# A change to a kernel

A Trainium2 kernel in raw Bass. Each change is traced through the code before it is run; then its result is given, and at the end why.

## The inputs

From the reference program:

~~~python
D_MODEL = 1024
BATCH = 1
SEQ = 512
DEPTH = 2
CTX_LEN = 256
GRID_W = 64
D_MIX = D_MODEL
ML_HEADS = 4
ML_DV = D_MIX // (2 * ML_HEADS)
ML_DK = ML_DV // 2
ML_CHUNK = 64
CONV_W = 5
NA_HEADS = 8
NA_DH = (D_MIX - ML_HEADS * ML_DV) // NA_HEADS
NA_WIN_H = 8
NA_WIN_W = 16
NA_QB = 16
NA_BAND_W = 2 * NA_WIN_W
ROPE_BASE = 10000.0
PEER_HEADS = 8
PEER_NKEYS = 128
PEER_EXPERTS = PEER_NKEYS * PEER_NKEYS
PEER_TOPK = 16
PEER_DKEY = 256
PEER_TB = 128
N_MOD = 6
ML_QK_W = 2 * ML_HEADS * ML_DK
ML_V_W = ML_HEADS * ML_DV
ML_G_W = 4 * ML_HEADS
NA_W = NA_HEADS * NA_DH
D_IN = ML_QK_W + 2 * ML_V_W + ML_G_W + 3 * NA_W
DEEPNORM_ALPHA = (2.0 * DEPTH) ** 0.25
DEEPNORM_BETA = (8.0 * DEPTH) ** -0.25
LN_EPS = 1e-5
kernel_name = 'hybrid_mlstm_natten_peer_dit'
_drawn_inputs = setup_inputs
def setup_inputs(seed: int = 0) -> dict:
    key = jax.random.key(seed)
    ks = jax.random.split(key, 20)
    f32 = jnp.float32
    def nrm(k, shape, scale):
        return scale * jax.random.normal(k, shape, f32)
    L = DEPTH
    gate_base = jnp.repeat(jnp.array([0.0, 3.0, 0.0, 3.0], f32), ML_HEADS)
    return {
        'x': nrm(ks[0], (BATCH, SEQ, D_MODEL), 1.0),
        'c': nrm(ks[1], (BATCH, D_MODEL), 1.0),
        'ctx': nrm(ks[2], (BATCH, CTX_LEN, D_MODEL), 1.0),
        'c_ctx': nrm(ks[3], (D_MODEL,), 1.0),
        'ada_w': nrm(ks[4], (L, D_MODEL, N_MOD * D_MODEL), D_MODEL ** -0.5),
        'ada_b': nrm(ks[5], (L, N_MOD * D_MODEL), 0.02),
        'w_in': nrm(ks[6], (L, D_MODEL, D_IN), D_MODEL ** -0.5),
        'b_gate': gate_base + nrm(ks[7], (L, ML_G_W), 0.1),
        'conv_w': nrm(ks[8], (L, CONV_W, ML_QK_W), CONV_W ** -0.5),
        'ml_norm_w': 1.0 + nrm(ks[9], (L, ML_V_W), 0.1),
        'na_rpb': nrm(ks[10], (L, NA_HEADS, 2 * NA_WIN_H - 1, 2 * NA_WIN_W - 1), 0.1),
        'w_out': nrm(ks[11], (L, D_MIX, D_MODEL), DEEPNORM_BETA * D_MIX ** -0.5),
        'ln1_w': 1.0 + nrm(ks[12], (L, D_MODEL), 0.1),
        'ln1_b': nrm(ks[13], (L, D_MODEL), 0.02),
        'peer_wq': nrm(ks[14], (L, D_MODEL, PEER_HEADS * PEER_DKEY), D_MODEL ** -0.5),
        'peer_keys': nrm(ks[15], (L, PEER_HEADS, 2, PEER_NKEYS, PEER_DKEY // 2), (PEER_DKEY // 2) ** -0.5),
        'peer_up': nrm(ks[16], (L, PEER_EXPERTS, D_MODEL), D_MODEL ** -0.5),
        'peer_down': nrm(ks[17], (L, PEER_EXPERTS, D_MODEL), DEEPNORM_BETA),
        'ln2_w': 1.0 + nrm(ks[18], (L, D_MODEL), 0.1),
        'ln2_b': nrm(ks[19], (L, D_MODEL), 0.02),
    }
def setup_inputs(seed=0):
    import zlib
    import numpy as np
    out = dict(_drawn_inputs(seed))
    spreads = {}
    factors = {'na_rpb': 4.967}
    for name, (base, spread) in spreads.items():
        noise = np.random.default_rng([zlib.crc32(name.encode()), seed]).standard_normal(out[name].shape)
        drawn = base * np.exp(spread * noise) if base else spread * noise
        out[name] = jnp.asarray(drawn.astype(out[name].dtype))
    for name, factor in factors.items():
        out[name] = (out[name] * factor).astype(out[name].dtype)
    return out
~~~

## The kernel

This version passes the check below. Parts that the changes do not touch are left out, as marked.

~~~python
import itertools
from contextlib import ExitStack
import numpy as np
import concourse.bass as bass
from concourse import mybir
F32 = mybir.dt.float32
U32 = mybir.dt.uint32
BF16 = mybir.dt.bfloat16
ALU = mybir.AluOpType
ACT = mybir.ActivationFunctionType
AX = mybir.AxisListType
P = 128
D = 1024
KD = D // P
L = 2
CTX, SEQ = 256, 512
NT, NCT = (CTX + SEQ) // P, CTX // P
T = CTX + SEQ
GRID_W = 64
ROWS = SEQ // GRID_W
MLH, DV, DK = 4, 128, 64
# ... lines 22 to 55 left out
C_ID, C_ROT, C_TRI, C_IOTA, C_KEEP, C_MASK, C_COS, C_SIN, C_END = 0, 128, 256, 512, 528, 528, 1552, 2064, 2576
def shape_constants():
# ... lines 58 to 65 left out
    c[:, C_TRI:C_TRI + P] = np.where(p[:, None] <= p[None, :], 0.0, MASKED)
    c[:, C_TRI + P:C_TRI + 2 * P] = np.where(p[:, None] >= p[None, :], 0.0, MASKED)
# ... lines 68 to 80 left out
class Chain:
    def __init__(self, eng, sem, token=None):
        self.eng, self.sem, self.token, self.n = eng, sem, token, 0
# ... lines 84 to 88 left out
    def restart(self):
        self.eng.sem_inc(self.token, 1)
        self.eng.sem_clear(self.sem)
        self.n = 0
def proj_jobs(l):
    jobs = []
    if l:
        jobs += [("T", k, "c", "va"[k % 2]) for k in range(KD)]
        for g in range(2):
            jobs += [("G", g, "x", "a"), ("G", g, "c", "a")]
        jobs += [("M", 2, "c", "a"), ("M", 3, "c", "a")] + [("V", t, "c", "va"[t % 2]) for t in range(NCT)]
        jobs += [("R", 0, "x", "v"), ("R", 1, "x", "v"), ("K", 0, "c", "a"), ("K", 1, "c", "a"),
                 ("X", 0, "x", "v"), ("K", 2, "c", "a"), ("R", 2, "x", "v"), ("K", 3, "c", "a"), ("R", 3, "x", "v")]
    else:
        for k in range(KD):
            jobs += [("T", k, "x", "v"), ("T", k, "c", "a")]
        for g in range(2):
            jobs += [("G", g, "x", "a"), ("G", g, "c", "a")]
        def ml(c):
            return [("M", c, "x", "a"), ("M", c, "c", "a")]
        jobs += ml(0) + ml(1) + [("X", 0, "x", "v")] + ml(2) + [("R", 0, "x", "v")] + ml(3) + [("R", 1, "x", "v")]
        for kind in "QK":
            for c in range(4):
                jobs += [(kind, c, "x", "va"[c % 2]), (kind, c, "c", "av"[c % 2])]
                if kind == "Q" and c < 2:
                    jobs.append(("R", 2 + c, "x", "v"))
        for t in range(NT):
            jobs.append(("V", t, "x", "va"[t % 2]))
        for t in range(NT):
            jobs.append(("O", t, "x", "a"))
    for t in range(NCT) if l else list(range(NCT, NT)) + list(range(NCT)):
        jobs.append(("B", t, "x", "va"[t % 2]))
    return jobs
# ... lines 122 to 125 left out
def before_mixing(l):
    return "R" if l else "O"
# ... lines 128 to 158 left out
    at, kept = {}, {}
# ... lines 160 to 176 left out
N_BLK = 21 * P
def at_f(i, j):
    return OFF_F[i] + (j - i) * P
def at_b(i, j):
    if i < NCT:
        return OFF_B[i] + ((j - NCT) * P if j >= NCT else 4 * P + j * P)
    return OFF_B[i] + (j - NCT) * P
# ... lines 184 to 192 left out
FOLDS = 4 * PH
FOLD_AT = (1, 3, 5, 7)
FOLD_EVAC_AT = (3, 5, 7, 9)
LATE_KEY_AT = 11
def attention_pairs(l):
# ... lines 198 to 203 stand in the diff
def turn_items(l):
    pairs, tiles, items = len(attention_pairs(l)), NT - (0 if l < L - 1 else NCT), []
    for p in range(pairs + 1):
        if p >= 1:
            items += [("job", 2 * (p - 1)), ("job", 2 * (p - 1) + 1)]
        if mlstm_tile_at(p, 2, tiles) is not None:
            items.append(("tile", mlstm_tile_at(p, 2, tiles)))
    return items
BAND_DMAS = NBAND * (P // BAND)
def last_job(jobs, kind):
    return max(n for n, j in enumerate(jobs) if j[0] == kind) + 1
# ... lines 215 to 230 left out
def build(nc, xin, cT, consts, ada_w, ada_b, w_in, wg, bg, convw, ml_norm_w, bias, w_out, ln1, wqT, keysT,
          updown, ln2, mod_d, negm_d, out):
    with ExitStack() as ctx:
# ... lines 234 to 236 left out
        CN = sb("CN", [P, C_KEEP])
# ... lines 238 to 243 left out
        ARENA_W = 46176
        arena = sb("arena", [P, ARENA_W])
        ident = CN[:, C_ID:C_ID + P]
        rot = CN[:, C_ROT:C_ROT + P]
        iota = CN[:, C_IOTA:C_IOTA + TOPK]
        class Region:
            def __init__(self, at=0):
                self.at = at
            def __call__(self, *shape):
                n = int(np.prod(shape))
                v = arena[:, self.at:self.at + n]
# ... lines 255 to 275 left out
        vml = r(NT, MLH, DV + 1)
# ... lines 277 to 279 left out
        mixer_top = r.at
        r = Region(mixer_top)
# ... lines 282 to 290 left out
        proj_top = max(r.at, wtok_at + KD * 512 + 2 * N_BLK)
# ... lines 292 to 298 left out
        assert r.at <= vml_at + NT * MLH * (DV + 1)
# ... lines 300 to 310 left out
        assert vband_at + KD * SEQ + SLICES * 512 <= vml_at + NCT * MLH * (DV + 1)
        r = Region(mixer_top)
# ... lines 313 to 315 left out
        assert r.at + T <= mixer_top + KD * T and lines_end + T <= wtok_at + 2 * KD * 512
        r = Region(wtok_at + KD * 512 + 2 * N_BLK)
# ... lines 318 to 342 left out
        r = Region(mixer_top)
        mixT = r(NT, KD, P)
        mixT_end = r.at
        assert 2 * N_BLK <= mixT_end - mixer_top
        H = r(NT, 512)
        stat = r(NT * MLH, 2)
        rstd = r(NT * MLH)
# ... lines 350 to 352 left out
        nwrow = r(512)
        heads_top = r.at
        late_negm = Region(ARENA_W - 2 * T)(2, T)
        negm = [Region(mixT_end)(2, T), late_negm, r(2, T), late_negm]
        assert r.at <= wtok_at + KD * 512 and 2 * T <= NT * 512
# ... lines 358 to 366 stand in the diff
        no_bias = r(CTX)
        probT = [r(512) for _ in range(JOB_SLOTS - 1)] + [Region(ARENA_W - 512)(512)]
        nmax = r(JOB_SLOTS)
        rsum = r(JOB_SLOTS)
        rinv = r(JOB_SLOTS)
        vlat_at = ARENA_W - 512 - ADA_GROUP - (NT - NCT) * 512
        assert vlat_at >= wd_at + 2 * N_BLK + 2 * 4 * LOC
        masks = Region(max(r.at, vlat_at + (NT - NCT) * 512))(NBAND, LOC)
        assert max(r.at, vlat_at + (NT - NCT) * 512) + NBAND * LOC <= ARENA_W - 2 * T
        def bias_row(half, head):
            at = biasb_at + (half * 4 + head) * LOC
            return arena[:, at:at + 2 * (no_bias_at - at)].rearrange("p (s n) -> p s n", s=2)[:, :, 0:LOC]
# ... lines 379 to 388 left out
        assert r.at <= mixer_top
# ... lines 390 to 392 left out
        assert vml_at + NCT * MLH * (DV + 1) <= ahead_scores_at and ahead_scores_at + PH * 2 * NKEY <= sigo_at + NCT * 512
# ... lines 394 to 421 left out
        assert r.at <= wd_at + 2 * N_BLK
# ... lines 423 to 443 left out
        ring = ([Region(mixer_top + n * 2 * D)(2 * D) for n in range(MIX_SLOTS)] + [Region(wo_at + n * 2 * D)(2 * D) for n in range(WO_SLOTS)]
# ... lines 445 to 449 left out
        def sem(name):
            if name not in sems:
                sems[name] = ctx.enter_context(nc.semaphore(name))
            return sems[name]
        barrier = sem("stage_barrier")
        bar_n = {}
        def meet(e, who):
            bar_n[who] = bar_n.get(who, 0) + 1
            e.drain()
            e.sem_inc(barrier, 1)
            e.wait_ge(barrier, 5 * bar_n[who])
            e.sem_inc(sem("stage_passed"), 1)
# ... lines 462 to 474 left out
        def _(e):
# ... lines 476 to 480 left out
            e.dma_start(CN[:], consts[:, 0:C_KEEP]).then_inc(sem("const_loaded"), 16)
# ... lines 482 to 485 left out
            for l in range(L):
                jobs = proj_jobs(l)
# ... lines 488 to 516 left out
                for n, (kind, c) in enumerate(order):
                    col = {"M": COL_ML, "Q": COL_NQ, "K": COL_NK}[kind] + c * P
                    if n >= 3:
                        e.wait_ge(sem("mixer.proj_mm"), chunk_end(jobs, order[n - 3]))
                    e.dma_start(wch[:, n % 3], wv[:, :, col:col + P]).then_inc(sem(f"mixer.wch_loaded{n % 3}"), 16)
                    if l and n == 2:
                        e.dma_start(wv1, wv[:, :, COL_V:COL_V + 512]).then_inc(sem("mixer.wtok_loaded0"), 16)
                        e.wait_ge(sem("mixer.proj_mm"), last_job(jobs, "G"))
# ... lines 525 to 531 left out
                if l == 0:
                    e.wait_ge(sem("mixer.proj_mm"), last_job(jobs, "X"))
                    load_tok(1)
                    e.wait_ge(sem("mixer.proj_mm"), last_job(jobs, "V"))
                    load_tok(2)
                def load_negm(h):
                    for d in range(2):
                        e.dma_start(negm[h][:, d, :], negm_d[l, d, h:h + 1, :].to_broadcast([P, T])).then_inc(sem(f"mixer.negm_loaded{h % 2}"), 16)
                e.wait_ge(sem("mixer.proj_mm"), last_job(jobs, "K"))
# ... lines 541 to 544 left out
                else:
                    e.wait_ge(sem("mixer.rope_done"), 4)
# ... lines 547 to 554 left out
                for h in range(2, MLH):
# ... lines 556 to 558 left out
                for n in range(2 * NBAND):
                    if n == 2:
                        e.wait_ge(sem("mixer.num_ready"), MLH * (NT - (0 if l < L - 1 else NCT)))
# ... lines 562 to 564 left out
                    e.dma_start(biasb[:, n % 2], bias[l, n // 2][:, 4 * (n % 2):4 * (n % 2) + 4, :]).then_inc(sem(f"mixer.bias_loaded{n % 2}"), 16)
# ... lines 566 to 599 left out
        def _(e):
# ... lines 601 to 626 left out
            for l in range(L):
                q_ctx = l < L - 1
                t0 = 0 if q_ctx else NCT
                jobs = proj_jobs(l)
                count = {"v": 0, "a": 0}
                freed = []
                def head_scores(h, i):
                    m, o = h * NT + i, (h % 2) * DK
                    if m == 0:
                        for w in "va":
                            e.wait_ge(sem(f"mixer.proj_evac_{w}"), sum(j[3] == w for j in jobs[:first_job(jobs, "B")]))
                        e.wait_ge(sem("mixer.rope_done"), 4)
                        e.wait_ge(sem("mixer.silu_ctx"), 4 if q_ctx else 2)
# ... lines 640 to 643 left out
                    if i < NCT and q_ctx:
# ... lines 645 to 648 left out
                for n, (kind, i, part, ev) in enumerate(jobs):
# ... lines 650 to 661 left out
                    if kind == "T":
                        tiles = range(NCT, NT) if part == "x" else range(NCT)
                        for a, t in enumerate(tiles):
# ... lines 665 to 702 left out
                    mm.then_inc(sem("mixer.proj_mm"), 1)
# ... lines 704 to 714 left out
                def head_sums(h, j):
                    m = h * (NT - t0) + j - t0
                    if j == t0:
                        e.wait_ge(sem("mixer.w_ready"), (h + 1) * NT)
                    if m >= 4 and m % 2 == 0:
                        e.wait_ge(sem("mixer.h_done"), m - 2)
                    bank = ps[4 + m % 4]
                    for d, src, at in ((0, list(range(j + 1)), at_f), (1, b_sources(j), at_b)):
                        for i in src:
                            mm = e.matmul(bank[:, d * (DV + 1):(d + 1) * (DV + 1)], WD2[h % 2][:, d, at(i, j):at(i, j) + P],
                                          vml[:, i, h, :], start=(i == src[0]), stop=(i == src[-1]))
                    mm.then_inc(sem("mixer.num_ready"), 1)
# ... lines 727 to 739 left out
                for h in range(1, MLH + 1):
                    if h == MLH:
                        e.wait_ge(sem("mixer.w_ready"), MLH * NT)
                        scores(0)
                        scores(1)
# ... lines 745 to 752 stand in the diff
                        kind, i = items[s - 2]
                        e.wait_ge(sem("mixer.pT_ready" if kind == "job" else "mixer.mlT_evac"), i + 1)
                    return ps[4 + s % 2]
                def turn(n):
                    e.wait_ge(sem("mixer.p_ready"), n + 1)
                    if n == 0:
                        e.wait_ge(sem("mixer.bands_placed"), 16 * BAND_DMAS)
                        e.wait_ge(sem("mixer.h_done"), MLH * (NT - t0))
# ... lines 761 to 776 left out
                def turn_mlstm(k):
                    e.wait_ge(sem("mixer.mlout"), k + 1)
                    bank = bank_for(("tile", k))
                    for h in range(MLH):
                        mm = e.transpose(bank[:, h * P:(h + 1) * P], H[:, t0 + k, h * P:(h + 1) * P], ident)
                    mm.then_inc(sem("mixer.mlT"), 1)
                for p in range(len(pairs) + 2):
# ... lines 784 to 790 left out
                    k = mlstm_tile_at(p, 2, NT - t0)
# ... lines 792 to 794 left out
                nt = NT - t0
# ... lines 796 to 829 left out
                def first_scores(h):
                    e.wait_ge(sem("experts.uT_ready"), 1)
                    e.wait_ge(sem("experts.wk_evac"), 4 * (h + 1))
                    if h == LEAD:
                        e.wait_ge(sem("experts.y_read"), nt)
                    key_scores(h, ps[4 + h] if h < LEAD else ps[2])
                for x in range(2 * nt):
# ... lines 837 to 849 left out
                for h in range(1, LEAD + 1):
# ... lines 851 to 853 left out
                    if h == 1:
                        e.wait_ge(sem("experts.y_read"), nt - 1)
                        for k in range(EARLY):
                            weigh(0, 0, k, k == 0)
                e.sem_inc(sem("pe_token"), 1)
                def unit(t, h, key_head, turn=None):
                    un = t * PH + h
                    for k in range(TOPK):
                        if k == TURN_AT and turn is not None:
                            turn_u(turn)
                        if key_head is not None and KEY_AT <= k < KEY_AT + KD:
                            if k == KEY_AT:
                                e.wait_ge(sem("experts.route_read"), un + LEAD + 2)
                                e.sem_inc(sem("pe_token"), 1)
# ... lines 868 to 938 left out
                def tile(t, more):
# ... lines 940 to 942 left out
                    if q_ctx and t >= CTX_AT:
# ... lines 944 to 954 left out
                    if more:
                        e.wait_ge(sem("experts.uT_ready"), t + 2)
                        e.sem_inc(sem("pe_token"), 1)
                    if q_ctx and t == CTX_AT - 1:
# ... lines 959 to 964 left out
                for t in range(nt):
                    tile(t, t + 1 < nt)
        @block.scalar
        def _(e):
# ... lines 969 to 973 left out
            for l in range(L):
                q_ctx = l < L - 1
                t0 = 0 if q_ctx else NCT
                jobs = proj_jobs(l)
                n_conv = [0]
                def silu(c):
# ... lines 980 to 982 left out
                    if q_ctx and c >= 2:
                        e.wait_ge(sem("mixer.rope_done"), c - 1)
                    if q_ctx or c >= 2:
                        e.activation(mlqk[:, c, 0:CTX], cvs_of(l, c)[:, 0:CTX], ACT.Silu).then_inc(sem("mixer.silu_ctx"), 1)
                    e.activation(ysil_of(l, c), cvs_of(l, c)[:, 260:772], ACT.Silu).then_inc(sem("mixer.silu_done"), 1)
                gc = gcol.rearrange("p (a t r) -> p a t r", a=4, t=NT)
                def decays(h, i):
                    m = h * NT + i
                    if m == 0:
                        e.wait_ge(sem("mixer.proj_evac_v"), ordinals(jobs)[first_job(jobs, "X")])
                        e.wait_ge(sem("mixer.proj_mm"), last_job(jobs, before_mixing(l)))
                        e.wait_ge(sem("mixer.rope_done"), 4)
# ... lines 995 to 1004 stand in the diff
                    n = SEQ if i < NCT else (i - NCT) * P
                    if n:
                        ins = e.activation(WD[:, 1, OFF_B[i]:OFF_B[i] + n], nm[:, 1, CTX:CTX + n], ACT.Exp, bias=gb)
                    if q_ctx and 0 < i < NCT:
                        ins = e.activation(WD[:, 1, OFF_B[i] + SEQ:OFF_B[i] + SEQ + i * P], nm[:, 1, 0:i * P], ACT.Exp, bias=gb)
                    ins.then_inc(sem("mixer.decay_ready"), 1)
                def gates_exp():
                    eF, eB = gate_lines[l][2:4]
                    e.wait_ge(sem("mixer.negm_ready"), 2)
                    ch.link(e.activation(eF, eF, ACT.Exp, scale=-1.0))
                    e.activation(eB, eB, ACT.Exp, scale=-1.0).then_inc(sem("mixer.gates_done"), 1)
                done = 0
                for n, (kind, i, part, ev) in enumerate(jobs):
# ... lines 1018 to 1026 left out
                    if kind in "VO" and l == 0:
                        e.wait_ge(sem("mixer.rope_done"), 4)
                    e.wait_ge(sem("mixer.proj_mm"), n + 1)
                    if kind == "T":
                        cnd = 1 if part == "x" else 0
                        ins = e.activation(u_cols(l, i, tc.start, tc.stop), bank[:, 0:width], ACT.Identity, scale=mod_scalar(l, SC1, i, cnd),
                                           bias=mod_scalar(l, SH1, i, cnd))
                    elif kind == "G":
# ... lines 1035 to 1037 left out
                        for s in range(4):
                            ins = e.activation((li, lf)[i][:, tc.start + s * piece:tc.start + (s + 1) * piece], bank[32 * s:32 * s + 8, 0:piece], ACT.Identity, bias=bgs[32 * s:32 * s + 8, i:i + 1])
# ... lines 1040 to 1050 left out
                    elif kind == "V":
                        ins = e.activation(vml[:, i, :, 0:DV], bank[:, :].rearrange("p (h d) -> p h d", h=MLH), ACT.Copy)
# ... lines 1053 to 1060 left out
                    if kind == "G" and i == 1 and part == "c":
                        e.wait_ge(sem("mixer.proj_evac_a"), done)
                        ch.link(e.activation(lnl, lf, ACT.Abs))
                        ch.link(e.activation(lnl, lnl, ACT.Exp, scale=-1.0))
                        e.activation(lnl, lnl, ACT.Ln, bias=1.0).then_inc(sem("mixer.ln_done"), 1)
# ... lines 1066 to 1086 left out
                for h in range(1, MLH):
# ... lines 1088 to 1099 left out
                def exponent(n):
# ... lines 1101 to 1105 left out
                    e.activation(prob[:, s, a0:512], ps[s][:, a0:512], ACT.Exp, bias=nmax[:, s:s + 1], scale=1.0 if a0 else -1.0,
# ... lines 1107 to 1109 left out
                e.wait_ge(sem("mixer.h_done"), MLH * (NT - t0))
                e.wait_ge(sem("eps_set"), 1)
                e.activation(rstd[:, t0 * MLH:], stat[:, t0 * MLH:, 1], ACT.Sqrt, bias=epsc[:, 0:1]).then_inc(sem("mixer.hsd"), 1)
                for p in range(len(pairs) + 1):
# ... lines 1114 to 1119 left out
                    k = mlstm_tile_at(p, 2, NT - t0)
                    if k is not None:
                        t = t0 + k
                        e.wait_ge(sem("mixer.mlT"), k + 1)
                        bank = ps[4 + items.index(("tile", k)) % 2]
                        e.activation(mixT[:, mix_at(l, t), 0:MLH, :], bank.rearrange("p (h t) -> p h t", h=MLH), ACT.Copy).then_inc(sem("mixer.mlT_evac"), 1)
                meet(e, "act")
                nt = NT - t0
                def root_first(m):
                    e.wait_ge(sem("experts.var1"), m + 1)
                    e.activation(sd[:, 0:1], mv[:, 1:2], ACT.Sqrt, bias=epsc[:, 0:1]).then_inc(sem("experts.sd1"), 1)
# ... lines 1131 to 1134 left out
                def keep_uT(t):
                    e.wait_ge(sem("experts.uT_mm"), t + 1)
                    e.sem_inc(sem("act_token"), 1)
                    e.wait_ge(sem("experts.key_mm"), t * PH)
                    e.sem_inc(sem("act_token"), 1)
# ... lines 1140 to 1142 left out
                def gate_exp(un, slot):
                    e.wait_ge(sem("experts.route_done"), un + 1)
                    e.sem_inc(sem("act_token"), 1)
                    e.activation(gate_all[:, bass.ds(slot * TOPK, TOPK)], gate_all[:, bass.ds(slot * TOPK, TOPK)], ACT.Exp).then_inc(sem("experts.gexp"), 1)
                def root(t):
                    e.wait_ge(sem("experts.var2"), t + 1)
                    e.sem_inc(sem("act_token"), 1)
                    e.activation(sd2[:, 0:1], mv2[:, 1:2], ACT.Sqrt, bias=epsc[:, 0:1]).then_inc(sem("experts.sd2"), 1)
# ... lines 1151 to 1162 left out
                def keep_x(k):
                    e.wait_ge(sem("ahead.turned"), k + 1)
                    e.activation(uTx[:, k, :], ps[4 + k % 2][:], ACT.Identity, scale=mod_scalar(l + 1, SC1, k, 1),
                                 bias=mod_scalar(l + 1, SH1, k, 1)).then_inc(sem("ahead.u_kept"), 1)
                def keep_piece(x, a):
# ... lines 1168 to 1173 left out
                    elif SECTIONS[x] == COL_V:
                        e.wait_ge(sem("experts.route_read"), (CTX_AT + 1) * PH + VML_SCORES + 1)
                        ins = e.activation(vml[:, NCT + a, :, 0:DV], bank.rearrange("p (h d) -> p h d", h=MLH), ACT.Copy)
# ... lines 1177 to 1222 left out
                def tile(t, more):
                    first, last = t == 0, PH - 1
                    turned = t + 1 if more else None
                    if q_ctx and t >= CTX_AT:
# ... lines 1227 to 1238 left out
                    if q_ctx and t == CTX_AT - 1:
                        for h in range(PH - LEAD - 1, PH):
                            unit(t, h, True, h - LEAD, ahead=True)
                    elif not q_ctx or t < CTX_AT:
# ... lines 1243 to 1246 left out
                    if not first:
                        e.wait_ge(sem("experts.tile_done"), t)
                        e.sem_inc(sem("act_token"), 1)
                    e.wait_ge(sem("experts.slot_done"), (t + 1) * PH * TOPK)
                    e.sem_inc(sem("act_token"), 1)
                    sums = [ps[x] for x in ACCUMULATORS[t % 2]]
                    e.activation(ysb[:, 0:512], sums[0][:], ACT.Copy)
                    if q_ctx and t >= CTX_AT:
# ... lines 1255 to 1261 left out
                    if not more and q_ctx:
# ... lines 1263 to 1272 left out
                for m in range(1, nt - 1):
# ... lines 1274 to 1277 left out
                root_first(nt - 1)
# ... lines 1279 to 1282 left out
                for t in range(nt):
                    tile(t, t + 1 < nt)
        @block.gpsimd
        def _(e):
            e.memset(epsc[:], EPS).then_inc(sem("eps_set"), 1)
            meet(e, "pool")
            for l in range(L):
                q_ctx = l < L - 1
                if l == 0:
                    for group in range(1, ADA_GROUPS):
# ... lines 1293 to 1299 left out
                            if m >= 2:
                                e.wait_ge(sem("adak_mm"), m - 1)
                            e.dma_start(adak[m % 2], ada_w[al, k * P:(k + 1) * P, i * ADA_GROUP:(i + 1) * ADA_GROUP]).then_inc(sem(f"adak_loaded{m % 2}"), 16)
                        if i:
                            e.wait_ge(sem("mod_row"), group + 1)
# ... lines 1305 to 1311 stand in the diff
                    for q in range(4):
# ... lines 1313 to 1320 stand in the diff
                for k in range(TOPK):
                    if k % RING == 0:
                        e.wait_ge(sem("experts.idx_ready"), k // RING + 1)
                    if k < MIX_SLOTS:
                        turned = min(2 * (k + 1) - t0, nt)
                        if turned > 0:
                            e.wait_ge(sem("experts.y_ready"), turned)
                    if k == MIX_SLOTS:
                        e.wait_ge(sem("experts.y_ready"), nt)
# ... lines 1330 to 1334 left out
                with e.Fori(1, nt * PH) as un:
                    for k in range(TOPK):
                        if k % RING == 0:
                            e.wait_ge(sem("experts.idx_ready"), un * 2 + (k // RING + 1))
                            e.sem_inc(sem("pool_token"), 1)
                        e.wait_ge(sem("experts.slot_done"), un * TOPK + (k + 1 - RING))
                        e.sem_inc(sem("pool_token"), 1)
                        gather(k)
        @block.vector
        def _(e):
# ... lines 1345 to 1351 left out
            def ada_row(group, dst, bias_row):
                i = group % ADA_PER_LAYER
                if SC1 // 2 == i or SC2 // 2 == i:
                    one = one_sc1 if SC1 // 2 == i else one_sc2
                    ins = e.scalar_tensor_tensor(out=dst, in0=ps[7][:], scalar=one[:, 0:1], in1=bias_row, op0=ALU.add, op1=ALU.add)
                else:
                    ins = e.tensor_tensor(dst, ps[7][:], bias_row, ALU.add)
# ... lines 1359 to 1367 left out
            for l in range(L):
                q_ctx = l < L - 1
                t0 = 0 if q_ctx else NCT
                jobs = proj_jobs(l)
# ... lines 1372 to 1376 left out
                def conv(c):
                    lo = 0 if (q_ctx or c >= 2) else 260
# ... lines 1379 to 1388 left out
                    for w in range(1, 5):
                        ins = e.scalar_tensor_tensor(out=cvb, in0=raw_of(l, c)[:, lo + w:772 + w], scalar=convs[:, c, w:w + 1], in1=cvb, op0=ALU.mult, op1=ALU.add)
# ... lines 1391 to 1393 left out
                def gates():
# ... lines 1395 to 1398 left out
                    for g, F, nM, back in ((gF, eF, nMf, False), (gB, eB, nMb, True)):
                        parts = [(0, CTX), (CTX, T)] if back else [(0, T)]
                        for what, src, dst in (("sum", lf, F), ("max", g, cum)):
# ... lines 1402 to 1404 left out
                            for a, b in parts:
                                v = [x[:, a:b][:, ::-1] if back else x[:, a:b] for x in (lnl if what == "sum" else src, src, dst)]
                                ops = (ALU.mult, ALU.add) if what == "sum" else (ALU.max, ALU.max)
                                ch.link(e.tensor_tensor_scan(v[2], v[0], v[1], start, *ops))
                                start = dst[:, a:a + 1] if back else None
                        ch.link(e.tensor_tensor(F, F, cum, ALU.add))
# ... lines 1411 to 1425 stand in the diff
                    e.wait_ge(sem("mixer.s_ready"), m + 1)
                    SX, SC = ps[m % 2], ps[2 + m % 2]
                    work = []
                    xs = max(i, NCT)
                    work.append((0, at_f(i, xs), SX, (xs - NCT) * P, (NT - xs) * P))
                    work.append((1, OFF_B[i], SX, 0, SEQ if i < NCT else (i - 1) * P))
                    if i < NCT and q_ctx:
                        work.append((0, at_f(i, i), SC, i * P, (NCT - i) * P))
                        work.append((1, OFF_B[i] + SEQ, SC, 0, (i + 1) * P))
                    for d, wa, S, sa, n in work:
                        ins = e.scalar_tensor_tensor(out=WD[:, d, wa:wa + n], in0=S[:, sa:sa + n], scalar=DK ** -0.5, in1=WD[:, d, wa:wa + n], op0=ALU.mult, op1=ALU.mult)
                    ins.then_inc(sem("mixer.w_ready"), 1)
                for n, (kind, i, part, ev) in enumerate(jobs):
# ... lines 1439 to 1457 left out
                    else:
                        if kind == "G" and i == 0 and part == "x":
                            conv(0)
                            conv(1)
                        if kind == "M" and i == 2:
                            gates()
                        if kind == "X":
                            conv(2)
# ... lines 1466 to 1475 stand in the diff
                        continue
                    bank = ps[job_bank(jobs, l, n)]
                    width = SEQ if part == "x" else CTX
                    tc = slice(CTX, T) if part == "x" else slice(0, CTX)
                    if kind == "B" or (kind == "V" and l == 0):
                        e.wait_ge(sem("mixer.rope_done"), 4)
                    e.wait_ge(sem("mixer.proj_mm"), n + 1)
                    if kind == "T":
                        cnd = 1 if part == "x" else 0
                        ins = e.tensor_scalar(u_cols(l, i, tc.start, tc.stop), bank[:, 0:width], mod_scalar(l, SC1, i, cnd), mod_scalar(l, SH1, i, cnd), ALU.mult, ALU.add)
                    elif kind == "X":
                        ins = e.tensor_copy(gcol, bank[:, 0:4 * NT * 8])
                    elif kind == "R":
# ... lines 1489 to 1494 left out
                        ch.link(e.tensor_tensor(mlqk[:, i, CTX:T], straight, turned, ALU.add))
                        e.sem_inc(sem("mixer.rope_done"), 1)
                        e.sem_inc(sem("mixer.proj_evac_v"), 1)
# ... lines 1498 to 1505 left out
                    elif kind == "V":
                        ins = e.tensor_copy(vml[:, i, :, 0:DV], bank[:, :].rearrange("p (h d) -> p h d", h=MLH))
# ... lines 1508 to 1516 left out
                def head_rows(h, j):
                    m = h * (NT - t0) + j - t0
                    at = 4 + m % 4
                    e.wait_ge(sem("mixer.num_ready"), m + 2)
                    o = (2 * NT + j) * 8 + h
                    dn = psum[:, at:at + 2, DV:2 * DV + 2:DV + 1]
                    for x in range(2):
                        ins = e.scalar_tensor_tensor(out=den[:, 2 + x, :], in0=psum[:, at + x, DV:2 * DV + 2:DV + 1], scalar=-1.0,
                                                     in1=gcol[:, o + 8 * x:o + 8 * x + NT * 8 + 5:NT * 8 + 4], op0=ALU.mult, op1=ALU.max)
                    ch.link(ins)
                    ch.link(e.tensor_tensor(den[:, 0:2, :], dn, den[:, 2:4, :], ALU.max))
                    ch.link(e.reciprocal(rden[:], den[:, 0:2, :]))
                    rows = [H[:, j + x, h * DV:(h + 1) * DV] for x in range(2)]
                    for x in range(2):
                        ins = e.tensor_scalar(rows[x], psum[:, at + x, 0:DV], rden[:, x, 0:1], None, ALU.mult)
                    ch.link(ins)
                    for x in range(2):
                        ins = e.scalar_tensor_tensor(out=rows[x], in0=psum[:, at + x, DV + 1:2 * DV + 1], scalar=rden[:, x, 1:2], in1=rows[x], op0=ALU.mult, op1=ALU.add)
                    ch.link(ins)
                    for x in range(2):
                        ins = e.bn_stats(bns[:, x, :], rows[x])
                    ch.link(ins)
                    for x in range(2):
                        e.bn_aggr(stat[:, (j + x) * MLH + h, :], bns[:, x, :]).then_inc(sem("mixer.h_done"), 1)
                pairs = attention_pairs(l)
                def find_max(p):
# ... lines 1543 to 1545 left out
                    if b < NBAND:
                        e.wait_ge(sem("mixer.bias_ready"), half + 1)
                        for x in range(2):
                            both = ps[at + x].rearrange("p (s n) -> p s n", s=2)
                            ins = e.tensor_tensor_reduce(both, both, bias_row(half % 2, 2 * (c % 2) + x), -1.0, -LOWEST, ALU.add, ALU.min, nmax[:, at + x:at + x + 1])
                    else:
# ... lines 1552 to 1574 stand in the diff
                        e.wait_ge(sem("mixer.nw_loaded"), 16)
                        ch.link(e.reciprocal(rstd[:, t0 * MLH:], rstd[:, t0 * MLH:]))
                    for h in range(MLH):
                        n = t * MLH + h
                        ins = e.tensor_scalar(H[:, t, h * DV:(h + 1) * DV], H[:, t, h * DV:(h + 1) * DV], stat[:, n, 0:1], rstd[:, n:n + 1], ALU.subtract, ALU.mult)
# ... lines 1580 to 1597 left out
                for p in range(len(pairs) + 3):
# ... lines 1599 to 1603 left out
                    k = mlstm_tile_at(p, 1, NT - t0)
                    if k is not None:
                        head_norm(t0 + k)
# ... lines 1607 to 1611 left out
                def residual_read(m):
# ... lines 1613 to 1616 left out
                    if q_ctx and m == NT - NCT:
# ... lines 1618 to 1623 left out
                def residual_rest(m):
# ... lines 1625 to 1627 left out
                    ch.link(e.scalar_tensor_tensor(out=w, in0=X[:, t, :], scalar=ALPHA, in1=w, op0=ALU.mult, op1=ALU.add))
# ... lines 1629 to 1635 left out
                    ch.link(e.scalar_tensor_tensor(out=X[:, t, :], in0=w, scalar=sd[:, 1:2], in1=ln1r[:, 1, :], op0=ALU.mult, op1=ALU.add))
# ... lines 1637 to 1639 left out
                if True:
                    nt = NT - t0
                    UN = TOPK
                    u_before = 0 if l == 0 else PH * NT
                    def route(un, slot, bank=2):
                        if q_ctx and isinstance(un, int) and un >= CTX_AT * PH:
                            e.wait_ge(sem("ahead.score_kept"), un - CTX_AT * PH + 1)
                            e.sem_inc(sem("experts.dve_token"), 1)
                            S = [kept_score(un - CTX_AT * PH)[:, hf] for hf in range(2)]
                        else:
                            e.wait_ge(sem("experts.key_mm"), un + 1)
                            e.sem_inc(sem("experts.dve_token"), 1)
# ... lines 1652 to 1663 left out
                        e.sem_inc(sem("experts.dve_token"), 1)
# ... lines 1665 to 1672 left out
                        lc.link(e.tensor_tensor(cand.rearrange("p (a b) -> p a b", a=TOPK), tv[:, 0, :].unsqueeze(2).to_broadcast([P, TOPK, TOPK]),
                                                tv[:, 1, :].unsqueeze(1).to_broadcast([P, TOPK, TOPK]), ALU.add))
# ... lines 1675 to 1688 left out
                        for hf in range(2):
# ... lines 1690 to 1695 left out
                            lc.link(e.tensor_reduce(e1[:, hf, :], o3, AX.X, ALU.add))
                            yield
                        lc.link(e.tensor_scalar(e1[:, 0, :], e1[:, 0, :], float(NKEY), float(l * NEXP), ALU.mult, ALU.add))
                        yield
                        e.tensor_tensor(eidx_all[:, bass.ds(slot * UN, UN)], e1[:, 0, :], e1[:, 1, :], ALU.add)
# ... lines 1701 to 1705 left out
                    def gate_norm(un, slot):
                        e.wait_ge(sem("experts.gexp"), un + 1)
                        e.sem_inc(sem("dve_token"), 1)
                        g = gate_all[:, bass.ds(slot * TOPK, TOPK)]
                        lc.link(e.tensor_reduce(gsum[:, 0:1], g, AX.X, ALU.add))
                        lc.link(e.reciprocal(gsum[:, 1:2], gsum[:, 0:1]))
                        lc.link(e.tensor_scalar(g, g, gsum[:, 1:2], None, ALU.mult))
                        e.sem_inc(sem("experts.gate_ready"), 1)
                    def early_dots():
                        lc.restart()
                        lc.link(e.tensor_copy(u, u_next))
                        for k in range(EARLY):
                            e.wait_ge(sem(f"rows{k}"), 32 * u_before + 16)
                            e.tensor_tensor_reduce(ring[k].bitcast(BF16)[:, 0:D], ring[k][:, 0:D], u, 1.0, 0.0, ALU.mult, ALU.add, dots[:, k:k + 1]).then_inc(sem("experts.dot_done"), 1)
                    def dot(un, k):
                        e.wait_ge(sem(f"rows{k % RING}"), un * 32 + (32 * u_before + 16 * (k // RING + 1)))
                        e.wait_ge(sem("experts.dot_done"), un * TOPK + (k - 1))
                        e.tensor_tensor_reduce(prod[:, k % 2, :], ring[k % RING][:, 0:D], u, 1.0, 0.0, ALU.mult, ALU.add, dots[:, k:k + 1]).then_inc(sem("experts.dot_done"), 1)
# ... lines 1724 to 1756 left out
                    def modulate(t, changed):
# ... lines 1758 to 1760 left out
                        e.sem_inc(sem("dve_token"), 1)
                        lc.link(e.tensor_tensor(u_next, rows_of(t), sc2r, ALU.mult))
                        yield
                        e.tensor_tensor(u_next, u_next, sh2r, ALU.add).then_inc(sem("experts.u_ready"), 1)
                        yield
                    def settle(t, late):
                        xt = rows_of(t)
                        if late:
                            e.wait_ge(sem("experts.g_row_changed"), 16)
                        e.wait_ge(sem("experts.acc_free"), t + 2)
                        e.sem_inc(sem("dve_token"), 1)
                        lc.link(e.tensor_tensor(ysb, ysb, g2r, ALU.mult))
                        e.sem_inc(sem("experts.g2_used"), 1)
                        yield
                        lc.link(e.scalar_tensor_tensor(out=ysb, in0=xt, scalar=ALPHA, in1=ysb, op0=ALU.mult, op1=ALU.add))
# ... lines 1776 to 1781 left out
                        e.sem_inc(sem("experts.var2"), 1)
# ... lines 1783 to 1786 left out
                        e.sem_inc(sem("dve_token"), 1)
# ... lines 1788 to 1790 left out
                        e.sem_inc(sem("experts.tile_done"), 1)
# ... lines 1792 to 1826 left out
                    e.sem_inc(sem("experts.route_read"), 1)
                    e.sem_inc(sem("experts.acc_free"), 1)
# ... lines 1829 to 1832 left out
                    e.tensor_tensor(u_next, u_next, sh2r, ALU.add).then_inc(sem("experts.u_ready"), 1)
# ... lines 1834 to 1845 left out
                    e.sem_inc(sem("experts.ln1_done"), 1)
# ... lines 1847 to 1850 left out
def kernel(**inputs):
# ... lines 1852 to 1873 left out
    args = [
# ... lines 1875 to 1896 left out
~~~

## The check

Each version is built for the chip and then run in the instruction-level simulator with its race detector on. The run must end, and the outputs must be finite and agree with the reference within bounds. A version can fail by a data race, a semaphore race, a deadlock, NaN or inf, wrong values, a read of memory that it has not written, or a refusal by the build. The simulator fills memory that was never written with NaN and refuses most reads of bytes that still belong to an earlier tile.

## Change 1, to the kernel above

~~~diff
--- before.py
+++ after.py
@@ -198,6 +198,11 @@
     return [(b, c) for b in range(NBAND + (NCT if l < L - 1 else 0)) for c in range(NAH // 2)]
 JOB_SLOTS = 4
 OUT_BANK = (6, 7)
+def sums_after_scores(x, tiles):
+    return [j for j in range(tiles) if min(j + 1, NT - 1) == x]
+def rows_after_products(x, tiles):
+    here = [(0, p) for p in range(tiles // 2) if 2 * p + 3 == x]
+    return here + [(1, p) for p in range(tiles // 2) if 2 * p + 3 - NT == x]
 def mlstm_tile_at(p, lag, tiles):
     k = p - lag
     return k if 0 <= k < tiles else None
@@ -358,9 +363,6 @@
         r = Region(wtok_at + KD * 512)
         WD2 = [r(2, N_BLK), Region(mixer_top)(2, N_BLK)]
         wd_at = r.at - 2 * N_BLK
-        def diagonal(h, i):
-            at, step = (wd_at, mixer_top)[h % 2] + at_f(i, i), N_BLK + at_b(i, i) - at_f(i, i)
-            return arena[:, at:at + 2 * step].rearrange("p (d n) -> p d n", d=2)[:, :, 0:P]
         biasb_at = r.at
         biasb = r(2, 4, LOC)
         no_bias_at = r.at
@@ -745,8 +747,8 @@
                     for x in range(NT):
                         if h < MLH:
                             head_scores(h, x)
-                        if h >= 1 and t0 + x < NT:
-                            head_sums(h - 1, t0 + x)
+                        for j in sums_after_scores(x, NT - t0):
+                            head_sums(h - 1, t0 + j)
                 def bank_for(item):
                     s = items.index(item)
                     if s >= 2:
@@ -995,10 +997,11 @@
                     e.wait_ge(sem("mixer.arg_ready"), m + 1)
                     if i == 0:
                         e.wait_ge(sem(f"mixer.negm_loaded{h % 2}"), 32 * (h // 2 + 1))
-                    if i >= t0:
-                        e.activation(diagonal(h, i), diagonal(h, i), ACT.Exp)
                     nm, WD = negm[h], WD2[h % 2]
                     gf, gb = gc[:, 0, i, h:h + 1], gc[:, 1, i, 4 + h:5 + h]
+                    if i >= t0:
+                        for d, at, g in ((0, at_f(i, i), gf), (1, at_b(i, i), gb)):
+                            e.activation(WD[:, d, at:at + P], WD[:, d, at:at + P], ACT.Exp, bias=g)
                     fs = max(i + 1, t0)
                     if fs < NT:
                         ins = e.activation(WD[:, 0, at_f(i, fs):at_f(i, fs) + (NT - fs) * P], nm[:, 0, fs * P:T], ACT.Exp, bias=gf)
@@ -1305,7 +1308,29 @@
                             for g in range(4):
                                 e.dma_start(mod_to[al, :, i, g, :], modrow1[32 * g:32 * g + 2, :]).then_inc(sem("mod_stored"), 16)
                     e.wait_ge(sem("mod_stored"), 64 * len(STORED_GROUPS))
+                t0 = 0 if q_ctx else NCT
+                nt = NT - t0
+                jobs = proj_jobs(l)
+                def args(h, i):
+                    nm, WD = negm[h], WD2[h % 2]
+                    if i >= t0:
+                        for d, at, tri in ((0, at_f(i, i), C_TRI), (1, at_b(i, i), C_TRI + P)):
+                            ins = e.tensor_tensor(WD[:, d, at:at + P], nm[:, d, i * P:(i + 1) * P], CN[:, tri:tri + P], ALU.add)
+                        ins.then_inc(sem("mixer.arg_ready"), 1)
+                    else:
+                        e.sem_inc(sem("mixer.arg_ready"), 1)
+                e.wait_ge(sem("mixer.proj_mm"), last_job(jobs, before_mixing(l)))
+                e.wait_ge(sem("mixer.rope_done"), 4)
+                e.wait_ge(sem("mixer.negm_loaded0"), 32)
+                for x in range(NT):
+                    args(0, x)
                 meet(e, "pool")
+                for h in range(1, MLH):
+                    e.wait_ge(sem(f"mixer.negm_loaded{h % 2}"), 32 * (h // 2 + 1))
+                    if h >= 2:
+                        e.wait_ge(sem("mixer.num_ready"), (h - 1) * nt)
+                    for x in range(NT):
+                        args(h, x)
                 e.wait_ge(sem("mixer.masks_loaded"), 16)
                 for n in range(2 * NBAND):
                     e.wait_ge(sem(f"mixer.bias_loaded{n % 2}"), 16 * (n // 2 + 1))
@@ -1313,8 +1338,6 @@
                         ins = e.tensor_tensor(biasb[:, n % 2, q, :], biasb[:, n % 2, q, :], masks[:, n // 2, :], ALU.add)
                     ins.then_inc(sem("mixer.bias_ready"), 1)
                 meet(e, "pool")
-                t0 = 0 if q_ctx else NCT
-                nt = NT - t0
                 def gather(k):
                     e.indirect_dma_start(ring[k % RING], None, updown,
                                          bass.IndirectOffsetOnAxis(ap=idx16[:, k:k + 1], axis=0)).then_inc(sem(f"rows{k % RING}"), 16)
@@ -1411,15 +1434,6 @@
                         e.tensor_scalar(nM, cum, -1.0, None, ALU.mult).then_inc(sem("mixer.negm_ready"), 1)
                         e.wait_ge(sem("mixer.negm_ready"), 2 if back else 1)
                 gc = gcol.rearrange("p (a t r) -> p a t r", a=4, t=NT)
-                def args(h, i):
-                    nm, WD = negm[h], WD2[h % 2]
-                    if i >= t0:
-                        e.scalar_tensor_tensor(out=WD[:, 0, at_f(i, i):at_f(i, i) + P], in0=nm[:, 0, i * P:(i + 1) * P], scalar=gc[:, 0, i, h:h + 1],
-                                               in1=CN[:, C_TRI:C_TRI + P], op0=ALU.add, op1=ALU.min)
-                        e.scalar_tensor_tensor(out=WD[:, 1, at_b(i, i):at_b(i, i) + P], in0=nm[:, 1, i * P:(i + 1) * P], scalar=gc[:, 1, i, 4 + h:5 + h],
-                                               in1=CN[:, C_TRI + P:C_TRI + 2 * P], op0=ALU.add, op1=ALU.min).then_inc(sem("mixer.arg_ready"), 1)
-                    else:
-                        e.sem_inc(sem("mixer.arg_ready"), 1)
                 def apply(h, i):
                     m, WD = h * NT + i, WD2[h % 2]
                     e.wait_ge(sem("mixer.decay_ready"), m + 1)
@@ -1466,10 +1480,6 @@
                             conv(3)
                     if kind == "B" and n == first_job(jobs, "B"):
                         e.wait_ge(sem("mixer.rope_done"), 4)
-                        e.wait_ge(sem("mixer.proj_mm"), last_job(jobs, before_mixing(l)))
-                        e.wait_ge(sem("mixer.negm_loaded0"), 32)
-                        for x in range(NT):
-                            args(0, x)
                     if kind == "B" and n > first_job(jobs, "B"):
                         apply(0, n - 1 - first_job(jobs, "B"))
                     if ev != "v":
@@ -1552,23 +1562,21 @@
                         ins = e.tensor_reduce(nmax[:, at:at + 2], psum[:, at:at + 2, LOC:512], AX.X, ALU.max, negate=True)
                     ins.then_inc(sem("mixer.nmax_ready"), 1)
                 for h in range(1, MLH + 1):
-                    if h < MLH:
-                        e.wait_ge(sem(f"mixer.negm_loaded{h % 2}"), 32 * (h // 2 + 1))
-                        if h >= 2:
-                            e.wait_ge(sem("mixer.num_ready"), (h - 1) * (NT - t0))
-                        args(h, 0)
                     for x in range(NT):
                         if h < MLH:
-                            if x + 1 < NT:
-                                args(h, x + 1)
                             apply(h, x)
-                        if h >= 1 and t0 + x < NT and x % 2:
-                            head_rows(h - 1, t0 + x - 1)
+                        for late, p in rows_after_products(x, NT - t0):
+                            if h - 1 - late >= 0:
+                                head_rows(h - 1 - late, t0 + 2 * p)
                         if h == MLH and x == 0:
                             e.wait_ge(sem("mixer.bands_placed"), 16 * BAND_DMAS)
                             ch.link(e.memset(no_bias, 0.0))
                         if h == MLH and x == 1:
                             find_max(0)
+                for x in range(NT):
+                    for late, p in rows_after_products(x, NT - t0):
+                        if late:
+                            head_rows(MLH - 1, t0 + 2 * p)
                 def head_norm(t):
                     if t == t0:
                         e.wait_ge(sem("mixer.hsd"), 1)
~~~

### Trace

1. Hunks in order.
 - Adds `sums_after_scores` and `rows_after_products`.
 - Drops `diagonal`.
 - PE: `head_sums` is re-timed (banks 4..7, `num_ready`, `h_done`).
 - Act: the diagonal Exp becomes two activations with `bias=g` on `WD`.
 - Pool: gains `args` on `nm`, `WD`, `CN`, incrementing `mixer.arg_ready`; head 0 comes before the meet, heads 1..3 after it; `t0`/`nt` move up.
 - Vector: loses `args` and its waits on `proj_mm`, `negm_loaded`, `num_ready`; `head_rows` is re-timed.

2. PE schedule, NT=6. With 6 tiles, `min(j + 1, NT - 1) == x` gives x=0 none, x=1 j0, x=2 j1, x=3 j2, x=4 j3, x=5 j4 and j5. With 4 tiles it gives x=1..4 for j0..j3. Every j appears once, in order, so m stays monotonic.

3. Vector schedule. With 6 tiles, 2p+3 is 3, 5, 7: x=3 takes p0, x=5 takes p1, and 7-6=1 takes p2 one head later. With 4 tiles, x=3 and x=5 take p0 and p1, none late. At h=1, x=1 the guard `h - 1 - late >= 0` skips. The tail loop runs head 3, p2. All pairs run once, in m order.

4. Can PE and Vector block each other? Layer 0, h=1: sums m=4 needs `h_done` 2, from rows(0,0) after apply(1,3), which needs `num_ready` 2, issued after scores(1,2). That is met. At h=2, m=6 needs `h_done` 4 (rows p1 at the end of h=1). m=8 needs 6, from the late rows at x=1, whose `num_ready` 6 came in h=1. m=10 needs 8, from rows at x=3. At h=4, m=22 needs 20, again from x=3; the tail rows need `num_ready` 24. No cycle there.

5. Are the PSUM banks 4+m%4 free on reuse? Even m waits for m-2, so pair (m-4, m-3) has been read. Bank reuse holds.

6. At h=4, x=0 Vector waits `bands_placed` with `h_done` at 16 rather than 18. The issuer's waits are left out. `find_max(0)` needs `bias_ready` 1; Pool's n=0 pass needs the masks and bias_loaded0, issued ahead of the n==2 `num_ready` wait.

7. Are the new Pool operands legal? `nm`, `WD`, `CN` are all SBUF, shape [128,128] fp32, and Pool may read SBUF. No PSUM operand appears.

8. Who orders `CN` before Pool's first read? Pool shows no wait on `const_loaded`. It waits on `mixer.proj_mm` past the T jobs, which need `ident` from the same DMA on PE. That reaches Pool through PE; PE's own wait is left out.

9. Pool's first writes to `WD2[0]`: the region's former users were ordered by Vector's waits and `ch.link`s ahead of the old `args`. Pool has `rope_done` 4, which is incremented after `ch.link`, so Vector work through R3 is complete. Later Vector evacuations name other buffers in the printed lines (`vml`). PE readers are covered by `last_job`. `WD2[1]` at `mixer_top` is written only after the meet.

10. Pool now waits on projections before its meet. Were the other engines' meet ahead of the projections, that would hang. Their meets are left out, but old `args(1, …)` wrote `WD2[1]` over projection space with only `negm_loaded1` printed, which fits a meet after the projections. The ada loop stands ahead of `args` on Pool in layer 0; where Vector raises `mod_row` is left out. How `mixer.*` is cleared between layers is also left out.

11. Numerics. Old: exp(min(negm+g, tri)). New: exp(negm+tri+g). Where tri is 0 the two differ only if negm+g exceeds 0, which a stabilised gate does not beyond rounding. Where masked, the sum is MASKED plus a finite term. The value of MASKED is left out; any strongly negative one saturates to about 0.

12. Act: `bias=g` reads `gcol`, written in the X job; `decays` waits `proj_evac_v` at m=0. The last off-diagonal activation carries `decay_ready`, and ScalarE is strict FIFO, so the diagonal is complete too. i=5 has n=384 and i=2 has fs=3, so `ins` always exists.

13. WD2 reuse: Vector dropped its `num_ready` wait. Pool's wait `(h - 1) * nt` precedes `arg_ready`, Act waits on that, Vector waits on Act. Closed transitively. `negm` is also safe: `decay_ready` implies Pool has read it, and H over `negm[0]` is written only after `w_ready`.

14. Does `arg_ready` still count completed work? In layer 1 t0=2, so i=0 and 1 take `e.sem_inc(sem("mixer.arg_ready"), 1)` while i=2..5 take `ins.then_inc`. By the Trainium skill's PSUM page, a sequencer-only increment waits only for earlier instructions to be dispatched, not completed.
 - Head 0: two sem_incs with nothing ahead of them; then the meet drains.
 - Head 1: values 7 and 8 by sem_inc; engine increments 9..12 follow.
 - Head 2: no drain. Pool waits `negm_loaded0` 64 and `num_ready` 4, then increments twice from the sequencer.

15. What does `num_ready` 4 prove? The fourth head-0 sum is issued at PE x=4 of h=1, after scores(1,4). Reuse of its score bank needs at most products through apply(1,2) or (1,3), hence `arg_ready` near 9 or 10. Pool's head-1 tiles 4 and 5 are unproven. The sync wait before loading `negm[2]` is left out; that load shares its semaphore `mixer.negm_loaded0` with head 0, so the printed lines demand nothing of head 1.

16. So Act's wait for `arg_ready` 12 (m=11) can be met by 10 engine increments plus the two sem_incs of head 2, with tile (1,5) still being written. Before the change, Vector ran apply(h-1,5), which waited on `decay_ready` and so on every earlier `args`, before the next head's sem_incs. That order left with the move. At h=3, `num_ready` 8 likewise leaves head 2's last tiles open.

17. Does Pool's FIFO rescue it? Engine instructions stay in order per core, but the sem_inc is not one of them. In ordinary timing Pool finishes early and values come out right, so only the race detector would object.

18. Weighing. The sums and rows schedule, banks and operands close. The remaining weakness is `mixer.arg_ready` in layer 1: two kinds of increment on Pool with no completion wait between heads. The forecast is a semaphore race, with a pass quite possible if the detector takes Pool's increments in program order.

Verdict before the run: it fails with a semaphore race (chance of passing: 45 in 100).

### Result

The version failed with a semaphore race.

~~~text
SemaphoreRace: Pool (I-20590) increments semaphore 204:mixer.arg_ready from 12 to 13 and is not ordered after Activation (I-15888)'s wait for it >= 10, which can be met by Pool (I-20583) (incremented it to 10) and also by this update: on hardware the wait may pass after either.
~~~

## Trying a fix

Steps 14 to 16 found it: Activation's wait for `mixer.arg_ready` >= 10 counts I-20583, tile (1,3), while I-20590, head 2's first bare `sem_inc`, raises 12 to 13 unordered after either. Pool must see its earlier increments land before each head; a wait there supplies that.

~~~diff
--- before.py
+++ after.py
@@ -1330,4 +1330,5 @@
                     if h >= 2:
                         e.wait_ge(sem("mixer.num_ready"), (h - 1) * nt)
+                    e.wait_ge(sem("mixer.arg_ready"), h * NT)
                     for x in range(NT):
                         args(h, x)
~~~

Heads 0 to h-1 raise `mixer.arg_ready` exactly `h * NT` times, so Pool's waits for 6, 12 and 18 need only its own earlier work and cannot deadlock. Each later increment then follows every increment that Activation's older waits count, at head 3 as well as head 2. The count starts at 0 in each layer, as Activation's `m + 1` already demands. The remaining risk is a second fault later in layer 1; the traced rows, banks and operands make that less likely. Chance of passing: 86 in 100.

The patched version passed the check.

The pass confirms the cause and that the wait cures the fault: Pool's next bare increment now follows completed ones, and nothing of the change is taken back. A chip did not run the patched version. The wait also stands in layer 0, where all increments ride on engine instructions, and at head 1, behind the meet's drain, so there it adds more order than needed. It gives up Pool issuing a head before the last one completes.

## Why change 1 failed

The deciding rule is from the Trainium skill's PSUM page: a sequencer-only increment waits for earlier instructions to be dispatched, not completed. An increment that a `>=` wait did not count but that could also meet it is safe only behind that wait or behind the increments it counted. Before the change, Vector's own program order put `apply(h - 1, 5)`, with its wait for `mixer.decay_ready`, between the heads. By that page a chip could also run the Exp over an unfinished diagonal; not run.

The trace in hindsight. The forecast was right, by the right cause; step 14 decided it.

Step 13 is false for heads 1 and 2 in layer 1 in "`decay_ready` implies Pool has read it": Act's wait can be met by the next head's `sem_inc` while Pool's tile, and so its read of `negm`, is unfinished.

Step 15 is incomplete in "Pool's head-1 tiles 4 and 5 are unproven": tile 3 is unproven too, as the message shows.

Step 16 is false in "10 engine increments plus the two sem_incs of head 2": heads 0 and 1 have eight engine increments. The 10 are six engine increments and four sequencer ones, leaving (1,4) and (1,5) open.

Step 17's "only the race detector would object" fits the run, but it is no promise for a chip: the PSUM page lets the increment overtake work in flight.

Steps 6, 8, 10 and 15 leaned partly on left-out lines. The patched version's pass settles the doubts of steps 6, 8, 10 and 11 for the simulator.

To carry over. When a producer moves to another engine and one semaphore mixes `sem_inc` with `then_inc`, check that each later `sem_inc` is ordered after every wait it could meet early, or after the increments that the wait counts. List the orderings the old engine's program order gave.
